# A change to a kernel

A Trainium2 kernel in raw Bass. Each change is traced through the code before it is run; then its result is given, and at the end why.

## The inputs

From the reference program:

~~~python
D_MODEL = 1024
BATCH = 1
SEQ = 256
DEPTH = 2
CHUNK = 64
RMS_EPS = 1e-6
DN_HEADS = 4
DN_DK = 128
DN_DV = 128
DN_CONV = 4
DN_QKV = 2 * DN_HEADS * DN_DK + DN_HEADS * DN_DV
DN_VAL = DN_HEADS * DN_DV
RET_HEADS = 4
RET_DK = 128
RET_DV = 128
RET_QK = RET_HEADS * RET_DK
RET_VAL = RET_HEADS * RET_DV
ROPE_BASE = 10000.0
GN_EPS = 1e-5
POOL_WINDOWS = (2, 4, 8, 16)
POOL_GROUPS = 4
POOL_GROUP = 128
POOL_WIDTH = POOL_GROUPS * POOL_GROUP
N_BRANCH = 3
D_FF = -(-8 * D_MODEL // (3 * 256)) * 256
IN_SIZES = (DN_QKV, DN_VAL, DN_HEADS, DN_HEADS, RET_QK, RET_QK, RET_VAL, RET_VAL, POOL_WIDTH, N_BRANCH * D_MODEL)
D_IN = sum(IN_SIZES)
HEAD_DIM = 64
ROPE_THETA = 10000.0
NORM_EPS = 1e-6
BLOCK = 128
A_HEADS = 6
IDX_HEADS = 8
IDX_DIM = 64
TOPK_MAX = 256
B_GROUPS = ((128, 1), (512, 4), (2048, 16))
B_HEADS_PER_GROUP = 4
B_HEADS = B_HEADS_PER_GROUP * len(B_GROUPS)
C_HEADS = 8
C_KV_HEADS = 2
C_WINDOW = 128
N_BRANCHES = 3
D_FF_2 = 4 * D_MODEL
def setup_inputs(seed=0):
    out = dict(first_inputs(seed))
    for name, value in second_inputs(seed + 1).items():
        if name != "x":
            out[name + "_2"] = value
    return out
def setup_inputs(seed=0):
    import zlib
    import numpy as np
    out = dict(_drawn_inputs(seed))
    spreads = {}
    factors = {'attn_norm_2': 3.274, 'idx_k_norm_2': 5.746, 'sinks_2': 8.0}
    for name, (base, spread) in spreads.items():
        noise = np.random.default_rng([zlib.crc32(name.encode()), seed]).standard_normal(out[name].shape)
        drawn = base * np.exp(spread * noise) if base else spread * noise
        out[name] = __import__('jax').numpy.asarray(drawn.astype(out[name].dtype))
    for name, factor in factors.items():
        out[name] = (out[name] * factor).astype(out[name].dtype)
    return out
~~~

## The kernel

This version passes the check below. Parts that the changes do not touch are left out, as marked.

~~~python
from contextlib import ExitStack
from itertools import chain
import numpy as np
import concourse.bass as bass
from concourse import mybir
F32 = mybir.dt.float32
F32R = mybir.dt.float32r
I32 = mybir.dt.int32
OP = mybir.AluOpType
AF = mybir.ActivationFunctionType
AX = mybir.AxisListType.X
P = 128
T = 256
D = 1024
DEPTH = 2
# ... lines 16 to 20 left out
RING = 4
TAIL = 2
# ... lines 23 to 26 left out
    at = 0
# ... lines 28 to 48 left out
class Job:
    def __init__(self, name, layer, ntile, nk, first, lead=False, tokens=False):
        self.name, self.layer, self.ntile, self.nk = name, layer, ntile, nk
        self.first, self.lead, self.tokens = first, lead, tokens
        self.nchunk = 4 if tokens else ntile * nk // 8
        self.banks = {}
    def steps(self):
        over = 0
        for c in range(self.nchunk):
            if self.lead and c == 0:
                continue
            full = self.ntile if c == self.nchunk - 1 else 8 * (c + 1) // self.nk // 2 * 2
            if self.tokens:
                over, done = 0, [0, 1] if c == self.nchunk - 1 else []
            else:
                done = list(range(over, full, 2))
                over = max(over, full + full % 2)
            yield ([self.first] if self.lead and c == 1 else []) + [self.first + c], done
def plan():
    jobs, at = {}, [0]
    def add(name, layer, ntile, nk, ring=None, lead=False, tokens=False, chunks=None):
        j = jobs[name, layer] = Job(name, layer, ntile, nk, at[0], lead, tokens)
        j.nchunk = chunks or j.nchunk
        at[0] += j.nchunk
        for m0 in range(0, ntile, 1 if tokens else 2):
            j.banks[m0] = next(ring) if ring else m0 // 2
# ... lines 75 to 77 left out
    four = turn(4, 5, 6, 7)
    for L in (0, 1):
# ... lines 80 to 85 left out
        jobs["mix", L] = [next(four), next(four)]
        add("gate0", L, 8, 8, four)
        add("gate1", L, 8, 8, four)
        add("wdn", L, 8, 4, four)
# ... lines 90 to 96 stand in the diff
        five = turn(6, 7, 0, 1, 2)
        add("q2a", L, 11, 8, five, lead=True)
        add("v2a", L, 2, 8, five, tokens=True)
        add("v2b", L, 2, 8, five, tokens=True)
# ... lines 101 to 104 left out
        add("wa", L, 8, 3, two)
        add("gate2", L, 8, 8, two)
# ... lines 107 to 113 stand in the diff
JOBS, NCHUNK = plan()
SHARED = {146 * L + c for L in (0, 1) for c in (4, 8, 12, 51, 54, 57, 60, 63)}
# ... lines 116 to 119 left out
    def up(self, *name, also=None):
        self.n += 1
        for key in (name, also):
            if key:
                assert self.value.setdefault(key, self.n) == self.n, key
        return self.sem, 1
    def now(self):
        assert self.n > 0
        return self.sem, self.n
    def at(self, *name):
        return self.sem, self.value[name] if self.counted else 1
# ... lines 131 to 138 left out
def wide(ap, axis, n):
    shape = list(ap.shape)
    shape.insert(axis, n)
    return ap.unsqueeze(axis).broadcast_to(shape)
def v3(t, n=T):
    return t[:, :].rearrange("p (m t) -> p m t", t=n)
def pair(t, j):
    return t[:, 512 * j:512 * j + 512]
def block(t, b):
    return t[:, 128 * b:128 * b + 128]
def rest(steps):
    for _ in steps:
        pass
# ... lines 152 to 161 left out
def after_step(steps, n, prepare):
    for i, s in enumerate(steps):
        yield s
        if i == n:
            prepare()
# ... lines 167 to 187 stand in the diff
ROPES += [(m, 2, "q2b") for m in range(11, 27, 2)]
def program(nc, ins, out):
    with ExitStack() as ctx:
# ... lines 191 to 201 left out
        hi, lo_v, lo_g, proj = signal("whi"), signal("wlo_dve"), signal("wlo_pool"), signal("proj")
        a_evac, v_evac = signal("evac_act"), signal("evac_dve")
        a_norm, v_norm, g_norm, e_norm = (signal(n) for n in ("norm_act", "norm_dve", "norm_pool", "norm_pe"))
# ... lines 205 to 209 left out
        a_br, v_br, g_br = (signal(n) for n in ("branch_act", "branch_dve", "branch_pool"))
        a_ffn, v_ffn = signal("ffn_act"), signal("ffn_dve")
        at = [16640]
        def sb(name, shape, dt=F32, offset=None):
            n = 4
            for x in shape[1:]:
                n *= x
            if offset is None:
                offset = at[0]
# ... lines 219 to 234 stand in the diff
        assert nslots >= 30, nslots
        area = nc.alloc_sbuf_tensor_at("area", [P, 30 * 1024], F32, offset=region)
        def slot(i, n=1):
            return area[:, 1024 * i:1024 * (i + n)]
        def slot_r(name, i, k):
            return sb(name, [P, k, T], F32R, offset=region + 4096 * i)
        bank = [ctx.enter_context(nc.psum_tensor(f"bank{i}", [P, 512], F32)) for i in range(8)]
        def C(name, table=CONST1):
            o, w = table[name]
            return cst[:, o:o + w]
        def C2(name):
            return C(name, CONST2)
        def Q(name, layer):
            first = layer < DEPTH
# ... lines 249 to 251 left out
        def xp(j):
            return xT[:, 2 * j:2 * j + 2, :].rearrange("p k t -> p (k t)")
        GAIN = {"mixpre0": Q("mixpre", 0), "mixpre1": Q("mixpre", 1), "ffnpre0": Q("ffnpre", 0), "ffnpre1": Q("ffnpre", 1),
# ... lines 255 to 278 left out
        R0, R1 = slot(0, 2), slot(2, 2)
        KZ, ST, RR, OR, SR, O2 = slot(4), slot(5), slot(6, 2), slot(8), slot(9), slot(10)
        PA, PB, PC = slot(25), slot(26), slot(22)
# ... lines 282 to 288 stand in the diff
        AB2, tmp2 = (SM[:, c:c + 16].rearrange("p (s c) -> p s c", s=2) for c in (192, 224))
        AB = SM[:, 192:208].rearrange("p (s c) -> p c s", s=2)
        sm3 = small[:, 0:64].rearrange("p (k c) -> p k c", c=8)
        QF = slot(0, 7)
# ... lines 293 to 320 left out
        def wlo_at(i):
            return (lo_g if i in SHARED else lo_v).at(i)
# ... lines 323 to 428 left out
        def scalar(a):
            table = [None]
            def ln_exp():
# ... lines 432 to 434 left out
            def act(dst, src, fn, scale=1.0, **more):
                if fn in (AF.Exp, AF.Ln):
                    ln_exp()
                elif fn in (AF.Silu, AF.Sigmoid, AF.Sin):
                    table[0] = str(fn)
                return a.activation(dst, src, fn, scale=scale, **more)
            def split(i):
                a.wait_ge(*landed(i))
                if i >= RING:
                    a.wait_ge(*proj.at("used", i - RING))
                a.copy(whi[:, i % RING, :], raw[:, i % RAW, :]).then_inc(*hi.up(i))
# ... lines 446 to 459 left out
            def high(norm, j, *ready):
                a.wait_ge(*ready)
                for k in (2 * j, 2 * j + 1):
                    h = act(hh[:, k, :], xT[:, k, :], AF.Copy, scale=GAIN[norm][:, k:k + 1])
                h.then_inc(*a_norm.up("high", norm, j))
            def square(norm, j):
                act(pair(SQ2, j), xp(j), AF.Square).then_inc(*a_norm.up("square", norm, j))
            def factor(norm, dst=RSB[:, :]):
                b = bank[NORM_BANK[norm]]
                a.wait_ge(*e_norm.at("sum", norm))
# ... lines 470 to 485 stand in the diff
                    square(then, j)
            def delta(L):
                act(hs(be), AB[:, 0:4, :], AF.Exp, scale=-1.0).then_inc(*a_dn.up("eb", L))
                a.wait_ge(*v_dn.at("u", L))
                act(u1, u1, AF.Exp, scale=-1.0).then_inc(*a_dn.up())
                a.wait_ge(*a_dn.now())
                act(u1, u1, AF.Ln, bias=C("one")).then_inc(*a_dn.up("soft", L))
                act(u2, Q("alog", L), AF.Exp).then_inc(*a_dn.up("rate", L))
                yield
                for j in range(4):
                    a.wait_ge(*e_dn.at("sums", L, j))
                    act(pair(SQ, j), bank[j][:, :], AF.Ln, bias=C("eps6")).then_inc(*a_dn.up("log", L, j))
# ... lines 498 to 614 left out
                merge(name, L, 3)
# ... lines 616 to 630 stand in the diff
                U3, A3 = v3(U), v3(QKV)
                def silu(m0):
# ... lines 633 to 635 left out
                    if m0 < 8:
                        a.wait_ge(*a_dn.now())
                        act(SQ[:, c], QKV[:, c], AF.Square).then_inc(*a_dn.up("sq", L, m0))
                def conv(m0):
                    a.wait_ge(*v_evac.at("qkv", L, m0))
                    for m in (m0, m0 + 1):
                        act(A3[:, m, :], U3[:, m, :], AF.Copy, scale=cw[:, m, 3:4]).then_inc(*a_dn.up("tap", L, m))
# ... lines 643 to 648 left out
                def rqk(m0):
                    a.copy(RQK[:, m0 * T:(m0 + 2) * T], copy_of("rqk", L, m0)[:, :]).then_inc(*a_evac.up("rqk", L, m0))
                def rv(m0):
# ... lines 652 to 670 left out
                a.wait_ge(*proj.at("wdn", L, 6))
                branch_high("wret", L, *v_ret.at("out", L))
# ... lines 673 to 680 stand in the diff
                def ffn(m0):
# ... lines 682 to 685 left out
                    a.wait_ge(*v_evac.at("gu", L, m0))
# ... lines 687 to 690 left out
                else:
                    for _ in range(8):
# ... lines 693 to 703 stand in the diff
                    yield 1
# ... lines 705 to 708 left out
            def second(L):
                norm = f"attn{L}"
                def keys():
                    a.wait_ge(*e_rope.at("half", L))
                    dst = REL[:, 256:512]
                    act(dst, bank[3][:, 0:T], AF.Ln, scale=1.0 / 64, bias=C("eps6")).then_inc(*a_rope.up("keylog", L))
                    a.wait_ge(*a_rope.now())
                    act(dst, dst, AF.Exp, scale=-0.5).then_inc(*a_rope.up("keyunit", L))
                def q_evac(name, base):
                    def evac(m0):
                        n = min(2, JOBS[name, L].ntile - m0)
                        m = m0 + base
                        if m == 10:
                            keys()
                        a.copy(QF[:, m * T:(m + n) * T], copy_of(name, L, m0)[:, 0:n * T]).then_inc(*a_evac.up(name, L, m0))
                        if m == 8:
                            a.wait_ge(*v_rope.at("key", L))
                            act(REL[:, 0:T], QF[:, 8 * T:9 * T], AF.Square).then_inc(*a_rope.up("keysquare", L))
# ... lines 727 to 737 left out
                def index(half):
# ... lines 739 to 743 left out
                    for c in range(2):
                        for k in range(4 // per):
                            a.wait_ge(*e_att.at("index", L, half, c, k))
                            act(rel[:, c, k * per:k * per + per, :], bank[2 * c + k][:, 0:per * nk].rearrange("p (n t) -> p n t", t=nk), AF.Relu,
                                scale=0.125 * 8.0 ** -0.5).then_inc(*a_att.up("rel", L, half, c, k))
# ... lines 749 to 782 left out
                def wb_high():
                    a.wait_ge(*proj.at("wa", L, 6))
# ... lines 785 to 789 left out
                def stream(then):
                    def evac(m0):
                        j = m0 // 2
# ... lines 793 to 807 stand in the diff
                    a.copy(FH[:, m0:m0 + 2, :], v3(f)).then_inc(*a_ffn.up("high", L, m0))
                def mlp(m0):
# ... lines 810 to 812 left out
                    a.wait_ge(*v_evac.at("up", L, m0))
                    act(f, f, AF.Square).then_inc(*a_ffn.up("square", L, m0))
                rest(project("up", L, mlp, lambda: factor(f"mlp{L}")))
# ... lines 816 to 822 stand in the diff
            a.wait_ge(s_par, 16)
# ... lines 824 to 835 left out
        def vector(v):
            def tt(dst, x, y, op):
                return v.tensor_tensor(dst, x, y, op)
            def ts(dst, x, s1, s2, op0, op1=None):
                return v.tensor_scalar(dst, x, s1, s2, op0, op1) if op1 else v.tensor_scalar(dst, x, s1, None, op0)
            def stt(dst, x, s, y, op0, op1):
                return v.scalar_tensor_tensor(out=dst, in0=x, scalar=s, in1=y, op0=op0, op1=op1)
            def split(i):
                if i not in SHARED:
                    v.wait_ge(*hi.at(i))
                    tt(wlo[:, i % RING, :], raw[:, i % RAW, :], whi[:, i % RING, :].bitcast(F32), OP.subtract).then_inc(*lo_v.up(i))
            def project(name, L, evac=None, hook=None):
                for chunks, done in JOBS[name, L].steps():
                    for i in chunks:
                        for s in STAGED[i]:
                            split(s)
                    if hook and len(chunks) == 2:
                        hook()
                    for m0 in done:
                        if evac:
                            evac(m0)
                    yield
            def bank_of(name, L, m0):
                return bank[JOBS[name, L].banks[m0]]
            def scaled(name, L, dst):
                def evac(m0):
                    v.wait_ge(*proj.at(name, L, m0))
                    tt(v3(dst[:, m0 * T:(m0 + 2) * T]), v3(bank_of(name, L, m0)), wide(RSB[:, :], 1, 2), OP.mult).then_inc(*v_evac.up(name, L, m0))
                return evac
            def low(norm, j):
                v.wait_ge(*a_norm.at("high", norm, j))
                for k in (2 * j, 2 * j + 1):
                    x = stt(hl[:, k, :], xT[:, k, :], GAIN[norm][:, k:k + 1], hh[:, k, :].bitcast(F32), OP.mult, OP.subtract)
                x.then_inc(*v_norm.up("low", norm, j))
            def factor(norm):
                v.wait_ge(*a_norm.at("factor", norm))
                if norm in BY_TOKEN:
                    w = v3(SQ2[:, 0:T], 128)
# ... lines 874 to 899 stand in the diff
                ts(be, be, 1.0, None, OP.add).then_inc(*v_dn.up())
# ... lines 901 to 904 left out
                ts(u1, a_, -1.0, None, OP.mult).then_inc(*v_dn.up())
# ... lines 906 to 908 left out
                stt(a_, a_, 0.0, u1, OP.max, OP.add).then_inc(*v_dn.up())
# ... lines 910 to 988 left out
                            v.tensor_copy(St, bank[1][:, :]).then_inc(*v_dn.up("S", L, n))
# ... lines 990 to 1052 left out
            def branch(name, L, merged=False):
                gate = BRANCH[name][3]
                def evac(m0):
# ... lines 1056 to 1059 left out
                    if name in FIRST_BRANCH:
                        tt(YY[:, c], b[:, :], gate[:, c], OP.mult).then_inc(*v_evac.up(name, L, m0))
                        return
                    tt(gate[:, c], b[:, :], gate[:, c], OP.mult).then_inc(*v_evac.up(name, L, m0))
                    if m0 == 6:
                        v.wait_ge(*v_evac.now())
                        v.wait_ge(*gated(BRANCH_BEFORE[name], L, m0))
                        tt(YY[:, c], YY[:, c], gate[:, c], OP.add).then_inc(*v_br.up("sum", name, L, m0))
                    if merged and m0:
                        merge(L, m0 // 2 - 1)
                yield from project(name, L, evac)
                if merged:
                    merge(L, 3)
# ... lines 1073 to 1088 stand in the diff
                U3, A3 = v3(U), v3(QKV)
                def conv(m0):
                    scaled("qkv", L, U)(m0)
# ... lines 1092 to 1134 left out
                run(mixers(dn, pooling(L)), fill)
                run(retention(L), fill)
# ... lines 1137 to 1144 stand in the diff
                    v.wait_ge(*a_ffn.at("high", L, i))
                    tt(FL[:, i, :], f_(i)[:, 0:T], FH[:, i, :].bitcast(F32), OP.subtract).then_inc(*v_ffn.up("low", L, i))
                def product(i):
                    v.wait_ge(*a_ffn.at("silu", L, i))
                    tt(f_(i)[:, 0:T], f_(i)[:, 0:T], f_(i)[:, T:2 * T], OP.mult).then_inc(*v_ffn.up("product", L, i))
                def ffn(m0):
                    i = m0 // 2
                    v.wait_ge(*proj.at("gu", L, m0))
                    tt(v3(f_(i)), v3(bank_of("gu", L, m0)), wide(RSB[:, :], 1, 2), OP.mult).then_inc(*v_evac.up("gu", L, m0))
# ... lines 1154 to 1157 left out
                gu = project("gu", L, ffn, lambda: factor(f"ffnpre{L}"))
                if L == 1:
                    for _ in range(8):
# ... lines 1161 to 1168 stand in the diff
                v.wait_ge(s_pos, 16)
                v.tensor_copy(ang, POS[:, 0:T]).then_inc(*v_rope.up())
                v.wait_ge(*v_rope.now())
                v.wait_ge(s_c2, 16)
                ts(ang, ang, C2("inv"), None, OP.mult).then_inc(*v_rope.up())
# ... lines 1174 to 1176 left out
                for name, dst, turn in (("sin", SIN, 0.0), ("cos", COS, 0.25)):
                    ts(n, ang, 1.0 / two_pi, turn, OP.mult, OP.add).then_inc(*v_rope.up())
                    v.wait_ge(*v_rope.now())
                    ts(n, n, big, None, OP.add).then_inc(*v_rope.up())
# ... lines 1181 to 1195 left out
            def second(L):
# ... lines 1197 to 1216 left out
                def q2a(m0):
# ... lines 1218 to 1228 left out
                def q2b(m0):
# ... lines 1230 to 1312 left out
                def gate2(m0):
                    if m0 == 0:
                        v.wait_ge(*v_evac.at("wa", L, 6))
# ... lines 1316 to 1324 left out
                rest(branch("wc", L, merged=True))
                def stream(name, then):
# ... lines 1327 to 1333 stand in the diff
                            low(then, j - 1)
# ... lines 1335 to 1341 stand in the diff
                    v.wait_ge(*a_ffn.at("high", L, m0))
                    tt(FL[:, m0:m0 + 2, :], v3(f_(m0)), FH[:, m0:m0 + 2, :].bitcast(F32), OP.subtract).then_inc(*v_ffn.up("low", L, m0))
                def mlp(m0):
                    v.wait_ge(*proj.at("up", L, m0))
                    stt(v3(f_(m0)), v3(bank_of("up", L, m0)), 0.0, wide(RSB[:, :], 1, 2), OP.max, OP.mult).then_inc(*v_evac.up("up", L, m0))
# ... lines 1347 to 1353 stand in the diff
                        x = stt(xT[:, k, :], xT[:, k, :], Q("final", L)[:, k:k + 1], RS[:, 0:T], OP.mult, OP.mult)
                    x.then_inc(*v_norm.up("out"))
# ... lines 1356 to 1366 left out
        def gpsimd(g):
            def tt(dst, x, y, op):
                return g.tensor_tensor(dst, x, y, op)
            def split(i):
                if i in SHARED:
                    g.wait_ge(*hi.at(i))
                    tt(wlo[:, i % RING, :], raw[:, i % RAW, :], whi[:, i % RING, :].bitcast(F32), OP.subtract).then_inc(*lo_g.up(i))
            def project(name, L, evac=None):
                for chunks, done in JOBS[name, L].steps():
                    for i in chunks:
                        for s in STAGED[i]:
                            split(s)
                    for m0 in done:
                        if evac:
                            evac(m0)
                    yield
            def squares(norm, j):
# ... lines 1384 to 1393 stand in the diff
                tt(v3(LT, 128), v3(MT, 128), wide(lev(s, True), 1, 8), OP.mult).then_inc(*g_dn.up("L", L, s))
            def delta(L):
# ... lines 1396 to 1465 left out
            def branch(name, L):
                gate = BRANCH[name][3]
                def evac(m0):
                    if name not in FIRST_BRANCH and m0 < 6:
                        c = slice(m0 * T, (m0 + 2) * T)
                        g.wait_ge(*v_evac.at(name, L, m0))
# ... lines 1472 to 1479 stand in the diff
            def first(L):
                qkv = project("qkv", L)
# ... lines 1482 to 1488 left out
                fill = chain(*(project(n, L) for n in ("pu", "z", "rqk", "rv", "rg", "gate0", "gate1")), branch("wdn", L),
                             project("gate2", L), branch("wpool", L))
                run(mixers(dn, pooling(L)), fill)
# ... lines 1492 to 1502 stand in the diff
                    f = QF[:, m * T:(m + n) * T]
                    if r == 0:
                        g.wait_ge(*v_rope.at("tables", L))
                    g.wait_ge(*e_rope.at("turned", L, r))
                    tt(v3(f), v3(f), wide(COS if kind == "key" else COSN, 1, n), OP.mult).then_inc(*g_rope.up("cos", L, r))
                def q2a(m0):
# ... lines 1509 to 1513 left out
                def q2b(m0):
# ... lines 1515 to 1529 left out
                fill = chain(project("q2b", L, q2b), flushing(), project("gate0", L), project("gate1", L), branch("wa", L),
                             project("gate2", L), branch("wb", L))
# ... lines 1532 to 1545 stand in the diff
            first(0)
            first(1)
# ... lines 1548 to 1550 left out
        def tensor(e):
            emptied = [None] * 8
            def fresh(b, then):
                if emptied[b]:
                    e.wait_ge(*emptied[b])
                emptied[b] = then
            def mm(ps, x, y, start, stop, skip=False):
                return e.matmul(ps, x, y, start=start, stop=stop, skip_group_check=skip)
            def mm3(ps, i, at, xh, xl, start, stop, skip=False):
                wh, wl = whi[:, i % RING, at:at + 128], wlo[:, i % RING, at:at + 128]
                mm(ps, wh, xh, start, False, skip)
                mm(ps, wh, xl, False, False, skip)
                return mm(ps, wl, xh, False, stop, skip)
# ... lines 1564 to 1572 stand in the diff
                job = JOBS[name, L]
                for chunks, done in job.steps():
                    if len(chunks) == 2:
                        b = job.banks[0]
                        e.wait_ge(*wlo_at(job.first))
                        e.wait_ge(*wlo_at(job.first + 1))
                        fresh(b, leaves(name, L, 0))
                        for j in range(4):
                            e.wait_ge(*ready(j))
# ... lines 1582 to 1609 left out
            def by_token(name, L):
                job = JOBS[name, L]
                for c in range(4):
# ... lines 1613 to 1617 left out
                    for j in range(2):
                        k = 2 * c + j
                        wh, wl = whi[:, i % RING, 512 * j:512 * j + 512], wlo[:, i % RING, 512 * j:512 * j + 512]
                        for s in range(2):
                            ps = bank[job.banks[s]][:, :]
                            xh, xl = hh[:, k, 128 * s:128 * s + 128], hl[:, k, 128 * s:128 * s + 128]
                            mm(ps, xh, wh, k == 0, False)
                            mm(ps, xl, wh, False, False)
                            x = mm(ps, xh, wl, False, k == 7)
                            if j == 1 and c == 3:
                                x.then_inc(*proj.up(name, L, s, also=("used", i) if s else None))
# ... lines 1629 to 1639 stand in the diff
                for k in range(nk - TAIL):
                    e.wait_ge(*ready(k))
                    e.wait_ge(*wlo_at(job.first + k))
                    for m in range(8):
                        x = term(k, m)
                    x.then_inc(*proj.up("used", job.first + k))
                for k in range(nk - TAIL, nk):
                    e.wait_ge(*ready(k))
                    e.wait_ge(*wlo_at(job.first + k))
                for j in range(4):
                    for k in range(nk - TAIL, nk):
                        for m in (2 * j, 2 * j + 1):
# ... lines 1652 to 1658 stand in the diff
                b = NORM_BANK[norm]
                fresh(b, a_norm.at("log", norm))
                for j in (1, 3):
                    e.wait_ge(*g_norm.at("squares", norm, j))
                    for k in range(2):
                        x = mm(bank[b][:, 0:T], C("ones"), pair(SQ2, j)[:, k * T:(k + 1) * T], (j, k) == (1, 0), (j, k) == (3, 1))
                x.then_inc(*e_norm.up("sum", norm))
            def post_sum(norm, j):
                b = NORM_BANK[norm]
                if j == 0:
                    fresh(b, a_norm.at("log", norm))
                e.wait_ge(*a_norm.at("square", norm, j))
                for k in range(2):
                    x = mm(bank[b][:, 0:T], C("ones"), pair(SQ2, j)[:, k * T:(k + 1) * T], (j, k) == (0, 0), (j, k) == (3, 1))
                if j == 3:
                    x.then_inc(*e_norm.up("sum", norm))
            def post(norm):
                return lambda m0: m0 and post_sum(norm, m0 // 2 - 1)
# ... lines 1677 to 1851 left out
            def first(L):
# ... lines 1853 to 1872 left out
                fill = chain(project("pu", L, *h), project("z", L, *h), project("rqk", L, *h), by_token("rv", L), project("rg", L, *h),
                             project("gate0", L, *h), project("gate1", L, *h), branch("wdn", L), project("gate2", L, *h), branch("wpool", L))
                run(mixers(dn, pooling(L)), fill)
# ... lines 1876 to 1889 stand in the diff
                def rope(r):
# ... lines 1891 to 1893 left out
                    else:
                        e.wait_ge(*a_evac.at(kind, L, (m - (11 if kind == "q2b" else 0)) // 2 * 2))
                    fresh(rope_bank(r), v_rope.at("sin", L, r))
                    mm(bank[rope_bank(r)][:, 0:n * T], C2("rot2"), QF[:, m * T:(m + n) * T], True, True).then_inc(*e_rope.up("turned", L, r))
                def q2a(m0):
# ... lines 1899 to 1906 left out
                def q2b(m0):
# ... lines 1908 to 1972 left out
                fill = chain(project("q2b", L, *h, after=q2b), flushing(), project("gate0", L, *h), project("gate1", L, *h), branch("wa", L),
                             project("gate2", L, *h), branch("wb", L))
# ... lines 1975 to 1984 stand in the diff
            first(0)
            first(1)
# ... lines 1987 to 1990 left out
        for engine in engines:
# ... lines 1992 to 2041 left out
    rest = 2.0 * np.pi - 6.28125
# ... lines 2043 to 2081 left out
def pack(order, inputs):
# ... lines 2083 to 2087 left out
    def tiles(a):
        k, m = a.shape[0] // P, a.shape[1] // P
        t = a.reshape(k, P, m, P).transpose(2, 0, 1, 3).reshape(-1, 8, P, P)
        return t.transpose(0, 2, 1, 3).reshape(-1, P, 1024)
    def rows(a):
# ... lines 2093 to 2095 left out
    def make(name, l):
# ... lines 2097 to 2106 left out
        direct = dict(wdn="w_branch_dn", wpool="w_branch_pool", wret="w_branch_ret", wout="w_out", wa="w_a_2", wb="w_b_2", wc="w_c_2",
                      wo="w_o_2", up="w_up_2")
        if name == "down":
            return rows(w["ffn_down"][l] if l < 2 else w["w_down_2"][l - 2])
# ... lines 2111 to 2117 stand in the diff
            return tiles(np.concatenate([c("aq"), c("ak"), c("ak"), c("iq"), c("ik"), c("ik"),
                                         c("ck", 0, 64), c("ck", 0, 64), c("ck", 64, 64), c("ck", 64, 64)], 1))
        if name == "q2b":
# ... lines 2121 to 2188 left out
~~~

## The check

Each version is built for the chip and then run in the instruction-level simulator with its race detector on. The run must end, and the outputs must be finite and agree with the reference within bounds. A version can fail by a data race, a semaphore race, a deadlock, NaN or inf, wrong values, a read of memory that it has not written, or a refusal by the build. The simulator fills memory that was never written with NaN and refuses most reads of bytes that still belong to an earlier tile. The race detector takes semaphore waits and drains, with what follows from them, as order. Queue order serves between TensorE's matmuls and transposes, except in the row-tile case below; on another engine it does not order a compute instruction's write after an earlier compute instruction's read, whatever the distance. It also counts as data races, when nothing orders them, two engines on one PSUM bank and 32-partition quadrant, reads included; two matmuls from different row tiles of one tiling mode into one bank and quadrant; and two Pool instructions in which different Q7 cores both read or both write the same 16 partitions, the cores being counted from each operand's start partition. A wait on an engine's compute instruction covers its earlier compute instructions. Most reads of SBUF or PSUM bytes last written under another tensor's name are refused, padding included.

## Change 1, to the kernel above

~~~diff
--- before.py
+++ after.py
@@ -90,7 +90,7 @@
         add("gate2", L, 8, 8, four)
         add("wpool", L, 8, 4, four)
         add("wret", L, 8, 4, four)
-        add("wout", L, 8, 8, four, lead=True)
+        add("wout", L, 8, 8, chunks=8)
         add("gu", L, 44, 8, four, lead=True)
         add("down", L, 8, 22, chunks=22)
     for L in (2, 3):
@@ -107,7 +107,7 @@
         add("wb", L, 8, 2, two)
         add("wc", L, 8, 4, two)
         four = turn(4, 5, 6, 7)
-        add("wo", L, 8, 8, four, lead=True)
+        add("wo", L, 8, 8, chunks=8)
         add("up", L, 32, 8, four, lead=True)
         add("down", L, 8, 32, chunks=32)
     return jobs, at[0]
@@ -167,21 +167,22 @@
 def late(prepare, steps):
     prepare()
     yield from steps
+BY_ROWS = ("wout", "wo", "down")
 def staged():
     out, n = {}, 2
     for j in (j for j in JOBS.values() if isinstance(j, Job)):
         for c in range(j.nchunk):
             i = j.first + c
-            held = (j.lead and c == 1) or (j.name == "down" and c == j.nchunk - 1)
+            held = (j.lead and c == 1) or (j.name in BY_ROWS and c == j.nchunk - 1)
             upto = min(i + RING - (1 if held else 0), NCHUNK)
             out[i] = list(range(n, upto))
             n = max(n, upto)
     return out
 STAGED = staged()
 NORM_BANK = {"mixpre0": 0, "ffnpre0": 0, "mixpre1": 4, "ffnpre1": 0, "attn2": 4, "mlp2": 0, "attn3": 4, "mlp3": 0,
-             "mixpost0": 0, "ffnpost0": 7, "mixpost1": 0, "ffnpost1": 7, "last": 7}
+             "last": 7}
 BY_TOKEN = ("mixpre0", "mixpre1", "attn2", "attn3")
-ON_ACT = ("rqk", "rv", "wout", "q2a", "q2b", "v2a", "v2b")
+ON_ACT = ("rqk", "rv", "q2a", "q2b", "v2a", "v2b")
 FIRST_BRANCH = ("wdn", "wa")
 BRANCH_BEFORE = {"wpool": "wdn", "wret": "wpool", "wb": "wa", "wc": "wb"}
 ROPES = [(0, 2, "q2a"), (2, 2, "q2a"), (4, 2, "q2a"), (6, 2, "q2a"), (8, 1, "key"), (9, 1, "q2a"), (10, 1, "q2a")]
@@ -219,16 +220,16 @@
                 at[0] += (n + 31) // 32 * 32
             return nc.alloc_sbuf_tensor_at(name, shape, dt, offset=offset)
         xT = sb("xT", [P, 8, T])
-        hh = sb("hh", [P, 8, T], F32R)
-        hl = sb("hl", [P, 8, T], F32R)
         raw = sb("raw", [P, RAW, 1024])
         whi = sb("whi", [P, RING, 1024], F32R)
         wlo = sb("wlo", [P, RING, 1024], F32R)
         cst = sb("cst", [P, N_CONST])
         par = sb("par", [P, N_PAR])
         small = sb("small", [P, N_SMALL])
+        RST = sb("RST", [P, 2])
+        hh = sb("hh", [P, 8, T], F32R)
+        hl = sb("hl", [P, 8, T], F32R)
         RSB = sb("RSB", [P, T])
-        RST = sb("RST", [P, 2])
         SW = sb("SW", [P, 8, 16], F32R)
         region = at[0]
         nslots = (nc.sbuf_usable_end - region) // 4096
@@ -282,7 +283,8 @@
         FH, FL = slot_r("FH", 0, 32), slot_r("FL", 8, 32)
         FT = slot(25, 2)
         COSR, SINR = RF[:, 0:T], RF[:, T:2 * T]
-        SQ2, MG, RS = slot(18, 2), slot(20, 2), slot(22)
+        SQ2, MT2, RS = slot(18, 2), slot(20, 2), slot(22)
+        DIAG, ACC, ACE, RSC = (RS[:, c:c + w] for c, w in ((0, 256), (256, 4), (264, 2), (272, 2)))
         a_, be, g_, eg, kx = (SM[:, 16 * i:16 * i + 8] for i in (0, 1, 2, 4, 5))
         G_, GL = SM[:, 48:56], SM[:, 56:64]
         u1, u2 = SM[:, 128:136], SM[:, 144:152]
@@ -470,16 +472,19 @@
                 act(dst, b[:, 0:T], AF.Ln, scale=1.0 / D, bias=C("eps6")).then_inc(*a_norm.up("log", norm))
                 a.wait_ge(*a_norm.now())
                 act(dst, dst, AF.Exp, scale=-0.5).then_inc(*a_norm.up("factor", norm))
-            def post(norm, name, L):
-                def evac(m0):
-                    b = bank[JOBS[name, L].banks[m0]]
-                    act(pair(SQ2, m0 // 2), b[:, :], AF.Square).then_inc(*a_norm.up("square", norm, m0 // 2))
-                    for m in (m0, m0 + 1):
-                        g = act(MG[:, m * T:(m + 1) * T], b[:, (m - m0) * T:(m - m0 + 1) * T], AF.Copy, scale=GAIN[norm][:, m:m + 1])
-                    g.then_inc(*a_evac.up(name, L, m0))
-                return evac
-            def post_finish(norm, then):
-                factor(norm, RS[:, 0:T])
+            def post_finish(norm, name, L, then):
+                for b in range(4):
+                    h = b // 2
+                    a.wait_ge(*proj.at(name, L, b))
+                    act(pair(SQ2, b), bank[b][:, :], AF.Square, scale=1.0 / 32, accum_out=ACC[:, b:b + 1]).then_inc(*a_norm.up("square", norm, b))
+                    if b % 2:
+                        a.wait_ge(*a_norm.now())
+                        a.wait_ge(*v_norm.at("eps", norm, h))
+                        act(RSC[:, h:h + 1], ACC[:, b:b + 1], AF.Ln, bias=ACE[:, h:h + 1]).then_inc(*a_norm.up())
+                        a.wait_ge(*a_norm.now())
+                        act(RSC[:, h:h + 1], RSC[:, h:h + 1], AF.Exp, scale=-0.5).then_inc(*a_norm.up())
+                        a.wait_ge(*a_norm.now())
+                        act(DIAG[:, 128 * h:128 * h + 128], C("eye"), AF.Copy, scale=RSC[:, h:h + 1]).then_inc(*a_norm.up("diag", norm, h))
                 for j in range(4):
                     high(then, j, *v_norm.at("added", then, j))
                 for j in range(4):
@@ -616,15 +621,13 @@
             def merge(name, L, j):
                 a.wait_ge(*gated(name, L, 2 * j))
                 a.copy(FH[:, 2 * j:2 * j + 2, :], v3(pair(YY, j))).then_inc(*a_br.up("sum", L, j))
-            def down(L, evac, settle):
-                job = JOBS["down", L]
+            def by_rows(name, L, settle={}):
+                job = JOBS[name, L]
                 for k in range(job.nchunk):
                     for i in STAGED[job.first + k]:
                         split(i)
                     if k in settle:
                         settle[k]()
-                for m0 in range(0, 8, 2):
-                    evac(m0)
             def first(L):
                 norm = f"mixpre{L}"
                 cw = Q("conv", L).rearrange("p (m i) -> p m i", i=4)
@@ -673,8 +676,8 @@
                 rest(fill)
                 rest(branch("wret", L, merged=True))
                 ln_exp()
-                rest(project("wout", L, post(f"mixpost{L}", "wout", L)))
-                post_finish(f"mixpost{L}", f"ffnpre{L}")
+                by_rows("wout", L)
+                post_finish(f"mixpost{L}", "wout", L, f"ffnpre{L}")
                 def product(i):
                     a.wait_ge(*v_ffn.at("product", L, i))
                     a.copy(FH[:, i, :], FT[:, 512 * (i % 4):512 * (i % 4) + T]).then_inc(*a_ffn.up("high", L, i))
@@ -693,11 +696,8 @@
                         next(gu)
                     run(positions(), gu)
                     rest(gu)
-                def ffn_out(m0):
-                    a.wait_ge(*proj.at("down", L, m0))
-                    post(f"ffnpost{L}", "down", L)(m0)
-                down(L, ffn_out, {1: lambda: product(21), 3: ln_exp})
-                post_finish(f"ffnpost{L}", "mixpre1" if L == 0 else "attn2")
+                by_rows("down", L, {1: lambda: product(21), 3: ln_exp})
+                post_finish(f"ffnpost{L}", "down", L, "mixpre1" if L == 0 else "attn2")
             def positions():
                 yield 4
                 for name in ("sin", "cos"):
@@ -793,15 +793,9 @@
                         high(then, j, *v_norm.at("added", then, j))
                         square(then, j)
                     return evac
-                def added(name, then):
-                    for chunks, done in JOBS[name, L].steps():
-                        for i in chunks:
-                            for s in STAGED[i]:
-                                split(s)
-                        for m0 in done:
-                            stream(then)(m0)
-                        yield
-                rest(added("wo", f"mlp{L}"))
+                by_rows("wo", L)
+                for m0 in range(0, 8, 2):
+                    stream(f"mlp{L}")(m0)
                 def mlp_high(m0):
                     f = FT[:, 256 * (m0 % 8):256 * (m0 % 8) + 512]
                     a.wait_ge(*a_ffn.at("square", L, m0))
@@ -816,7 +810,9 @@
                 def last(m0):
                     a.wait_ge(*v_norm.at("added", "last", m0 // 2))
                     square("last", m0 // 2)
-                down(L, stream("attn3") if L == 2 else last, {0: lambda: mlp_high(30)})
+                by_rows("down", L, {0: lambda: mlp_high(30)})
+                for m0 in range(0, 8, 2):
+                    (stream("attn3") if L == 2 else last)(m0)
                 if L == 3:
                     factor("last", RS[:, 0:T])
             ln_exp()
@@ -874,26 +870,24 @@
                     tt(w, v3(RSB, 128), wide(C("eye"), 1, 2), OP.mult).then_inc(*v_norm.up())
                     v.wait_ge(*v_norm.now())
                     v.tensor_reduce(RST[:, :], w, AX, OP.add).then_inc(*v_norm.up("turned", norm))
-            def post_finish(norm, then):
-                def times(j):
-                    tt(v3(pair(MG, j)), v3(pair(MG, j)), wide(RS[:, 0:T], 1, 2), OP.mult).then_inc(*v_norm.up())
-                    return v_norm.now()
+            def post_finish(norm, name, L, then):
+                for b in range(4):
+                    v.wait_ge(*a_norm.at("square", norm, b))
+                    v.tensor_copy(pair(MT2, b), bank[b][:, :]).then_inc(*v_norm.up("copied", norm, b))
+                    if b % 2 == 0:
+                        ts(ACE[:, b // 2:b // 2 + 1], ACC[:, b:b + 1], 1e-6, None, OP.add).then_inc(*v_norm.up("eps", norm, b // 2))
                 def add(j):
-                    tt(xp(j), xp(j), pair(MG, j), OP.add).then_inc(*v_norm.up("added", then, j))
-                v.wait_ge(*a_norm.at("factor", norm))
-                w = times(0)
-                v.wait_ge(*w)
+                    v.wait_ge(*e_norm.at("back", norm, j))
+                    for m in (2 * j, 2 * j + 1):
+                        x = stt(xT[:, m, :], bank[j][:, T * (m % 2):T * (m % 2) + T], GAIN[norm][:, m:m + 1], xT[:, m, :], OP.mult, OP.add)
+                    x.then_inc(*v_norm.up("added", then, j))
                 add(0)
-                v.wait_ge(*g_norm.at("scaled", norm, 1))
                 add(1)
                 low(then, 0)
-                w = times(2)
+                add(2)
                 low(then, 1)
-                v.wait_ge(*w)
-                add(2)
+                add(3)
                 low(then, 2)
-                v.wait_ge(*g_norm.at("scaled", norm, 3))
-                add(3)
                 low(then, 3)
             def delta(L):
                 v.wait_ge(*a_dn.at("eb", L))
@@ -1073,16 +1067,13 @@
             def merge(L, j):
                 v.wait_ge(*a_br.at("sum", L, j))
                 tt(FL[:, 2 * j:2 * j + 2, :], v3(pair(YY, j)), FH[:, 2 * j:2 * j + 2, :].bitcast(F32), OP.subtract).then_inc(*v_br.up("merged", L, j))
-            def down(L, evac, settle):
-                job = JOBS["down", L]
+            def by_rows(name, L, settle={}):
+                job = JOBS[name, L]
                 for k in range(job.nchunk):
                     for i in STAGED[job.first + k]:
                         split(i)
                     if k in settle:
                         settle[k]()
-                for m0 in range(0, 8, 2):
-                    if evac:
-                        evac(m0)
             def first(L):
                 norm = f"mixpre{L}"
                 cw = Q("conv", L).rearrange("p (m i) -> p m i", i=4)
@@ -1137,8 +1128,8 @@
                 branch_low("wret", L)
                 rest(fill)
                 rest(branch("wret", L, merged=True))
-                rest(project("wout", L))
-                post_finish(f"mixpost{L}", f"ffnpre{L}")
+                by_rows("wout", L)
+                post_finish(f"mixpost{L}", "wout", L, f"ffnpre{L}")
                 def f_(i):
                     return FT[:, 512 * (i % 4):512 * (i % 4) + 512]
                 def ffn_low(i):
@@ -1161,8 +1152,8 @@
                         next(gu)
                     run(positions(), gu)
                 rest(gu)
-                down(L, None, {0: lambda: ffn_low(20), 1: lambda: product(21), 2: lambda: ffn_low(21)})
-                post_finish(f"ffnpost{L}", "mixpre1" if L == 0 else "attn2")
+                by_rows("down", L, {0: lambda: ffn_low(20), 1: lambda: product(21), 2: lambda: ffn_low(21)})
+                post_finish(f"ffnpost{L}", "down", L, "mixpre1" if L == 0 else "attn2")
             def positions():
                 ang, n = ROPE[:, 0:256], ROPE[:, 256:512]
                 yield 4
@@ -1327,7 +1318,7 @@
                     def evac(m0):
                         j = m0 // 2
                         v.wait_ge(*proj.at(name, L, m0))
-                        tt(xp(j), xp(j), (bank[j] if name == "down" else bank_of(name, L, m0))[:, :], OP.add).then_inc(*v_norm.up("added", then, j))
+                        tt(xp(j), xp(j), bank[j][:, :], OP.add).then_inc(*v_norm.up("added", then, j))
                         if then == "last":
                             return
                         if j:
@@ -1335,7 +1326,9 @@
                         if j == 3:
                             low(then, 3)
                     return evac
-                rest(project("wo", L, stream("wo", f"mlp{L}")))
+                by_rows("wo", L)
+                for m0 in range(0, 8, 2):
+                    stream("wo", f"mlp{L}")(m0)
                 def f_(m0):
                     return FT[:, 256 * (m0 % 8):256 * (m0 % 8) + 512]
                 def mlp_low(m0):
@@ -1347,7 +1340,9 @@
                     if m0:
                         mlp_low(m0 - 2)
                 rest(project("up", L, mlp, lambda: factor(f"mlp{L}")))
-                down(L, stream("down", "attn3" if L == 2 else "last"), {0: lambda: mlp_low(30)})
+                by_rows("down", L, {0: lambda: mlp_low(30)})
+                for m0 in range(0, 8, 2):
+                    stream("down", "attn3" if L == 2 else "last")(m0)
                 if L == 3:
                     v.wait_ge(*a_norm.at("factor", "last"))
                     for k in range(8):
@@ -1384,10 +1379,7 @@
                 if j % 2:
                     g.wait_ge(*a_norm.at("square", norm, j))
                     tt(pair(SQ2, j), pair(SQ2, j), pair(SQ2, j - 1), OP.add).then_inc(*g_norm.up("squares", norm, j))
-            def post_finish(norm, then):
-                g.wait_ge(*a_norm.at("factor", norm))
-                for j in (1, 3):
-                    tt(v3(pair(MG, j)), v3(pair(MG, j)), wide(RS[:, 0:T], 1, 2), OP.mult).then_inc(*g_norm.up("scaled", norm, j))
+            def all_squares(then):
                 for j in range(4):
                     squares(then, j)
             def levels_of(L, s):
@@ -1472,8 +1464,8 @@
                         g.wait_ge(*gated(BRANCH_BEFORE[name], L, m0))
                         tt(YY[:, c], YY[:, c], gate[:, c], OP.add).then_inc(*g_br.up("sum", name, L, m0))
                 yield from project(name, L, evac)
-            def down(L):
-                job = JOBS["down", L]
+            def by_rows(name, L):
+                job = JOBS[name, L]
                 for k in range(job.nchunk):
                     for i in STAGED[job.first + k]:
                         split(i)
@@ -1492,11 +1484,11 @@
                 run(retention(L), fill)
                 rest(fill)
                 rest(branch("wret", L))
-                rest(project("wout", L))
-                post_finish(f"mixpost{L}", f"ffnpre{L}")
+                by_rows("wout", L)
+                all_squares(f"ffnpre{L}")
                 rest(project("gu", L))
-                down(L)
-                post_finish(f"ffnpost{L}", "mixpre1" if L == 0 else "attn2")
+                by_rows("down", L)
+                all_squares("mixpre1" if L == 0 else "attn2")
             def second(L):
                 def rope(r):
                     m, n, kind = ROPES[r]
@@ -1532,14 +1524,12 @@
                 run(attention(index, attend), fill)
                 rest(fill)
                 rest(branch("wc", L))
-                def stream(then):
-                    return lambda m0: squares(then, m0 // 2)
-                rest(project("wo", L, stream(f"mlp{L}")))
+                by_rows("wo", L)
+                all_squares(f"mlp{L}")
                 rest(project("up", L))
-                down(L)
+                by_rows("down", L)
                 if L == 2:
-                    for j in range(4):
-                        squares("attn3", j)
+                    all_squares("attn3")
             for j in range(4):
                 squares("mixpre0", j)
             g.wait_ge(s_head, 16)
@@ -1564,9 +1554,9 @@
             def leaves(name, L, m0):
                 if name == "wo":
                     return v_norm.at("added", f"mlp{L}", m0 // 2)
-                if name == "down" and L > 1:
+                if name == "down":
                     return v_norm.at("added", "attn3" if L == 2 else "last", m0 // 2)
-                return (a_evac if name in ON_ACT or name == "down" else v_evac).at(name, L, m0)
+                return (a_evac if name in ON_ACT else v_evac).at(name, L, m0)
             def stream_ready(norm):
                 return lambda j: v_norm.at("low", norm, j)
             def project(name, L, xh, xl, ready, hook=None, after=None):
@@ -1629,11 +1619,47 @@
                             elif j == 1 and s == 1:
                                 x.then_inc(*proj.up("used", i))
                     yield
-            def down(L, ready, after=None):
-                job = JOBS["down", L]
+            def tokens(name, L, ready, norm, then):
+                job = JOBS[name, L]
+                nk = job.nchunk
+                for b in range(4):
+                    fresh(b, v_norm.at("copied", norm, b))
+                def term(k, b):
+                    i, s, f = job.first + k, 128 * (b // 2), 512 * (b % 2)
+                    wh, wl = whi[:, i % RING, f:f + 512], wlo[:, i % RING, f:f + 512]
+                    xh, xl = FH[:, k, s:s + 128], FL[:, k, s:s + 128]
+                    mm(bank[b][:, :], xh, wh, k == 0, False, True)
+                    mm(bank[b][:, :], xl, wh, False, False, True)
+                    return mm(bank[b][:, :], xh, wl, False, k == nk - 1, True)
+                for k in range(nk):
+                    e.wait_ge(*ready(k))
+                    e.wait_ge(*wlo_at(job.first + k))
+                    if k < nk - TAIL:
+                        for b in range(4):
+                            x = term(k, b)
+                        x.then_inc(*proj.up("used", job.first + k))
+                for b in range(4):
+                    for k in range(nk - TAIL, nk):
+                        x = term(k, b)
+                        if b == 3 and k < nk - 1:
+                            x.then_inc(*proj.up("used", job.first + k))
+                    x.then_inc(*proj.up(name, L, b, also=("used", job.first + nk - 1) if b == 3 else None))
+                for s in range(2):
+                    e.wait_ge(*a_norm.at("diag", norm, s))
+                    e.wait_ge(*v_norm.at("copied", norm, 2 * s + 1))
+                    for j in range(4):
+                        if s == 0:
+                            fresh(j, v_norm.at("added", then, j))
+                        for m in (2 * j, 2 * j + 1):
+                            c = T * (m % 2) + 128 * s
+                            x = mm(bank[j][:, c:c + 128], block(MT2, 8 * s + m), block(DIAG, s), True, True)
+                        if s:
+                            x.then_inc(*e_norm.up("back", norm, j))
+            def by_rows(name, L, ready, after=None):
+                job = JOBS[name, L]
                 nk = job.nchunk
                 for j in range(4):
-                    fresh(j, leaves("down", L, 2 * j))
+                    fresh(j, leaves(name, L, 2 * j))
                 def term(k, m):
                     return mm3(bank[m // 2][:, m % 2 * T:m % 2 * T + T], job.first + k, 128 * m, FH[:, k, :], FL[:, k, :],
                                k == 0 and m % 2 == 0, k == nk - 1, True)
@@ -1652,7 +1678,7 @@
                             x = term(k, m)
                         if j == 3 and k < nk - 1:
                             x.then_inc(*proj.up("used", job.first + k))
-                    x.then_inc(*proj.up("down", L, 2 * j, also=("used", job.first + nk - 1) if j == 3 else None))
+                    x.then_inc(*proj.up(name, L, 2 * j, also=("used", job.first + nk - 1) if j == 3 else None))
                     if after:
                         after(2 * j)
             def norm_sum(norm):
@@ -1876,14 +1902,10 @@
                 run(retention(L), fill)
                 rest(fill)
                 rest(branch("wret", L))
-                post_norm = f"mixpost{L}"
-                rest(project("wout", L, FH, FL, lambda j: v_br.at("merged", L, j), after=post(post_norm)))
-                post_sum(post_norm, 3)
+                tokens("wout", L, lambda k: v_br.at("merged", L, k // 2), f"mixpost{L}", f"ffnpre{L}")
                 norm = f"ffnpre{L}"
                 rest(project("gu", L, hh, hl, stream_ready(norm), lambda: norm_sum(norm)))
-                post_norm = f"ffnpost{L}"
-                down(L, lambda k: v_ffn.at("low", L, k), post(post_norm))
-                post_sum(post_norm, 3)
+                tokens("down", L, lambda k: v_ffn.at("low", L, k), f"ffnpost{L}", "mixpre1" if L == 0 else "attn2")
             def second(L):
                 norm = f"attn{L}"
                 h = hh, hl, stream_ready(norm)
@@ -1975,10 +1997,10 @@
                 run(attention(index, attend), fill)
                 rest(fill)
                 rest(branch("wc", L))
-                rest(project("wo", L, FH, FL, lambda j: v_br.at("merged", L, j)))
+                by_rows("wo", L, lambda k: v_br.at("merged", L, k // 2))
                 norm = f"mlp{L}"
                 rest(project("up", L, hh, hl, stream_ready(norm), lambda: norm_sum(norm)))
-                down(L, lambda k: v_ffn.at("low", L, k // 2 * 2), post("last") if L == 3 else None)
+                by_rows("down", L, lambda k: v_ffn.at("low", L, k // 2 * 2), post("last") if L == 3 else None)
                 if L == 3:
                     post_sum("last", 3)
             e.wait_ge(s_head, 16)
@@ -2111,7 +2133,7 @@
         if l > 1:
             l -= 2
         if name in direct:
-            return tiles(w[direct[name]][l])
+            return (rows if name in BY_ROWS else tiles)(w[direct[name]][l])
         a = w["w_in_2"][l]
         c = lambda n, lo=0, m=None: a[:, S2[n][0] + lo:S2[n][0] + (lo + m if m else S2[n][1])]
         if name == "q2a":
~~~

### Trace

1. The hunks, in order.
- plan(): "wout" and "wo" lose the four-bank turn and the lead, keep 8 chunks, and take banks 0..3.
- BY_ROWS extends the "held" staging rule to both. NORM_BANK loses the post norms, and ON_ACT loses "wout".
- SBUF: hh and hl move behind small and RST. MG becomes MT2 (slots 20, 21). RS (slot 22) is cut into DIAG 0:256, ACC 256:260, ACE 264:266 and RSC 272:274.
- ScalarE: post_finish squares banks 0..3 with accum_out, then makes factor and diagonal. by_rows replaces down.
- VectorE: copies each bank into MT2, adds eps, then adds "bank * gain + xT". by_rows is added.
- GpSimd: all_squares and by_rows; the "scaled" multiply goes.
- TensorE: tokens() for wout and the first down; by_rows for wo and the second down.
- Host: wout and wo are packed by rows.

2. Do bank turns or chunk numbers shift? 8*8//8 = 8 chunks, as before, so SHARED and NCHUNK stand. Four tiles pairs taken from a turn of four bring it back to its start, so gu's banks are unchanged. "up" also starts at the same bank. No shift.

3. Can staging deadlock? Take wout with first = F. At k=0, split(F+3) waits for used(F-1), the end of wret. At k=5, split(F+8) waits for used(F+4). At k=6, split(F+9) waits for used(F+5), signalled by "if k < nk - TAIL" with nk-TAIL = 6. At k=7, "held" makes upto F+10, so the list is empty and used(F+6), which comes only in the tail, is not needed. gu then opens with F+10 and F+11, which need used(F+6) and used(F+7). Both precede the "back" phase on TensorE. gu's first two chunks, F+8 and F+9, are already staged. For down, nk = 22 gives the same pattern with used(19) as the last one needed. No cycle.

4. Are the tokens() matmuls right? Stationary FH[:, k, s:s+128] is contraction by 128 tokens; moving wh is 512 columns. Bank b holds tokens 128*(b//2) and features 512*(b%2). Each output fills one 2 KiB bank, and start is true only at k=0's first product. The three products are xh·wh, xl·wh and xh·wl. The k loop runs 0..5 over all four banks; the tail runs 6 and 7 per bank. rows() supplies chunk k as the 128 rows with all 1024 columns, as down had. Orientation and packing agree.

5. Bank access during the tail: proj(name, L, b) is raised on bank b's last matmul, and TensorE goes on to bank b+1. ScalarE waits for it, squares, and increments "square". VectorE waits for "square" before tensor_copy of the same bank. Two readers never meet in one bank. Bank 3's increment carries both keys with one value, which up() permits.

6. The statistic: scale 1/32 squared gives x²/1024, so ACC[b] is half a mean. VectorE forms ACE = ACC[even] + 1e-6; ScalarE takes Ln(ACC[odd] + ACE), then Exp(-0.5·). Waits: "a.wait_ge(*a_norm.now())" after the odd square covers its accumulator; eps(h) covers ACE. Ln to Exp, and Exp to the scale operand of the diagonal, each have a now() wait. The Trainium skill (VectorE page) reports a ScalarE accumulator output used as the next scale being read stale without a semaphore; here the semaphores are present.

7. Can ScalarE and VectorE block each other? ScalarE at b=1 needs eps(0), which VectorE issues after square(0). VectorE at b=1 needs square(1), which ScalarE raises before waiting for eps. The same holds for b=3 with eps(1).

8. Return transpose: lhsT = block(MT2, 8s+m) is [token, feature], rhs = block(DIAG, s). The result is [feature, token] times the token's factor, placed at column 256*(m%2)+128*s. s=0, m=0 goes to bank 0 column 0; s=1, m=7 reads MT2 columns 1920..2047 and goes to bank 3 column 384. Pair(MT2, 3) wrote 1536..2047. All operands are fp32, 128 columns wide. Each start clears bits only, as the skill's PSUM page says, so the earlier columns keep their data.

9. Does the s=0 write to banks 2 and 3 destroy unread projections? tokens() set emptied[b] to copied(norm, b); "fresh(j, v_norm.at("added", then, j))" first waits for that. For j=2 the wait is copied(2), which follows square(2). ScalarE reaches square(2) after diag(0), without needing TensorE's return. Safe and live.

10. VectorE add(j) waits for back(j), raised after bank j's s=1 half, so TensorE is then only in later banks. The stt has one PSUM tensor, an SBUF gain column and SBUF xT, which is legal. "added" sits on the second stt and covers both. ScalarE's high waits for added; low waits for high, which closes the VectorE read-after-write of xT. norm_sum in bank 0 waits for added(then, 0).

11. Removed waits: the RS factor and "scaled" waits protected MG, whose multiplications are gone. MT2 reuse at ffnpost: its copy follows square, proj(down), and thus TensorE's earlier return reads. DIAG and ACC reuse follows the same chain. SQ2's square output is overwritten by square(then, j) only after added, which descends from diag, so the two writes are ordered. The earlier GpSimd and TensorE reads of SQ2 precede the next projection.

12. New reads: C("eye") on ScalarE for ffnpost1 falls after CONST2 may be loaded. The attn2 factor, in BY_TOKEN, reads the same columns later still, so they stay valid. Who else holds RS columns 256..273? PC is slot 22 in pooling; its results reach wout through the branch sums and "merged". Other slot uses are in left-out lines, as are the DMA waits that reload parameters.

13. wo: fresh(j, leaves("wo")) waits on the previous readers of banks 0..3 as recorded by attention, whose lines are left out. ready is merged k//2, written by branch("wc", merged=True) before by_rows on each engine. VectorE uses bank[j], ScalarE only stages chunks in by_rows and reads xT, and the host packs by rows. The m-odd first matmul has start false after m-even cleared the bank, on disjoint columns: the idiom is sound.

14. Final down with post("last"): TensorE at j=1 waits for ScalarE square("last", 0). ScalarE gets there because it splits nothing that needs the tail. Live.

15. SBUF order: the same tensors in another order, with the total unchanged; RST pads to 32 bytes either way. The slot assertion is unaffected.

16. Weighing: no fault follows from the printed lines. The riskiest new access is the return matmul into banks whose projections are still being read; fresh() on copied(norm, j), itself behind square(norm, j), closes it. Remaining doubt lies in unseen users of slot 22's upper columns, removed signal names in hidden waits, and attention's bank records. The forecast is a pass.

Verdict before the run: it passes the check (chance of passing: 77 in 100).

### Result

The version passed the check. It also gave the right result on a Trainium2 chip.

## Why change 1 passed

A near version failed with a data race:

~~~text
PsumBankConflict: PSUM bank conflict (core 0): Activation READ(bank0) and the earlier DVE READ(bank0) both use PSUM bank 0, partitions 0-31, and nothing orders them: the earlier instruction is DVE instruction #254 and engine Activation is only synchronized with DVE instructions through #251.
Prior Instruction I-4927 : DVE TensorCopy wait:S[proj]>=80 out=[dt.float32@area_61_set+20480:[[30720, 128], [1, 512]]] in=[dt.float32@bank0_set:[[512, 128], [1, 512]]]  update:S[norm_dve]++1
[cut]
~~~

From that version to this one:

~~~diff
--- before.py
+++ after.py
@@ -873,8 +873,7 @@
             def post_finish(norm, name, L, then):
                 for b in range(4):
-                    v.wait_ge(*proj.at(name, L, b))
+                    v.wait_ge(*a_norm.at("square", norm, b))
                     v.tensor_copy(pair(MT2, b), bank[b][:, :]).then_inc(*v_norm.up("copied", norm, b))
                     if b % 2 == 0:
-                        v.wait_ge(*a_norm.at("square", norm, b))
                         ts(ACE[:, b // 2:b // 2 + 1], ACC[:, b:b + 1], 1e-6, None, OP.add).then_inc(*v_norm.up("eps", norm, b // 2))
                 def add(j):
@@ -1651,5 +1650,4 @@
                     for j in range(4):
                         if s == 0:
-                            e.wait_ge(*a_norm.at("square", norm, j))
                             fresh(j, v_norm.at("added", then, j))
                         for m in (2 * j, 2 * j + 1):
~~~

In `post_finish` two engines read every projection bank: ScalarE squares `bank[b]` and VectorE copies it into `MT2`. ScalarE waits for `proj.at(name, L, b)`. VectorE waits for `v.wait_ge(*a_norm.at("square", norm, b))`, so its read starts only after ScalarE's has completed. The same wait makes `copied` imply `square`. `fresh(j, ...)`, which first waits for `copied`, therefore keeps the return matmuls off a bank that either engine still reads, without a separate wait for the square.

In the near version the copy waited for `proj` only, and its square wait stood after the copy, on even banks alone. ScalarE and VectorE were released by the same matmul. The message shows that copy, "DVE TensorCopy wait:S[proj]>=80", reading `bank0`, against an Activation read of `bank0`, partitions 0-31, with nothing ordering them. The Activation instruction is cut from the message; it is likely the `Square` of bank 0.

The deciding rule, in the check's text and on the Trainium skill's PSUM page, is that two engines on one bank and quadrant conflict even when both only read. That page measured ScalarE-read with VectorE-read raising the error and mostly returning wrong data, so the near version would be harmful on a chip; that was not run. The passing version also gave the right result on a chip.

The trace in hindsight. The forecast was right. Step 5 decided it: it orders ScalarE's square before VectorE's copy on each bank and concludes that the two readers never meet. Step 9 adds that `copied(2)` follows `square(2)`, so the return matmul cannot overtake either reader. Steps 12 and 13 rested partly on left-out lines, namely the other users of slot 22, the parameter reloads and attention's bank records. The simulator pass settles those doubts for the check, as well as the hidden waits on removed signal names raised in step 16.

To carry over. When a change makes ScalarE and VectorE both read the same PSUM bank after one matmul, check that one reader waits for the other's completion and not only for the matmul, and that TensorE's next write to the bank waits for a signal that covers both reads.
